# A change to a kernel

A Trainium2 kernel in Tile for eight cores. Each change is traced through the code before it is run; then its result is given, and at the end why.

## The inputs

From the reference program:

~~~python
D_MODEL = 1024
BATCH = 1
SEQ = 1024
DEPTH = 1
CHUNK = 64
N_META = 16
N_SB_HEADS = 8
SB_HEAD_DIM = 64
SB_WIDTH = N_SB_HEADS * SB_HEAD_DIM
CONV_CHANNELS = 512
CONV_KERNEL = 31
MIX_WIDTH = SB_WIDTH + CONV_CHANNELS
IN_COLS = 3 * SB_WIDTH + 2 * CONV_CHANNELS
D_FF = ((8 * D_MODEL // 3 + 255) // 256) * 256
QUERY_BLOCK = 128
EPS = 1e-6
kernel_name = "hybrid_stickbreak_conformer_conv_block"
_drawn_inputs = setup_float32
def setup_float32(seed: int = 0) -> dict:
    key = jax.random.key(0)
    ks = jax.random.split(key, 16)
    f32 = jnp.float32
    nrm = lambda k, shape, s: jax.random.normal(k, shape, f32) * s
    return {
        "x": jax.random.normal(ks[0], (BATCH, SEQ, D_MODEL), f32),
        "meta_tokens": nrm(ks[1], (N_META, D_MODEL), 1.0),
        "mix_norm_g": 1.0 + nrm(ks[2], (DEPTH, D_MODEL), 0.02),
        "w_in": nrm(ks[3], (DEPTH, D_MODEL, IN_COLS), D_MODEL ** -0.5),
        "conv_dw_w": nrm(ks[4], (DEPTH, CONV_KERNEL, CONV_CHANNELS), CONV_KERNEL ** -0.5),
        "conv_dw_b": nrm(ks[5], (DEPTH, CONV_CHANNELS), 0.02),
        "conv_ln_g": 1.0 + nrm(ks[6], (DEPTH, CONV_CHANNELS), 0.02),
        "conv_ln_b": nrm(ks[7], (DEPTH, CONV_CHANNELS), 0.02),
        "w_out": nrm(ks[8], (DEPTH, MIX_WIDTH, D_MODEL), MIX_WIDTH ** -0.5),
        "ffn_norm_g": 1.0 + nrm(ks[9], (DEPTH, D_MODEL), 0.02),
        "w_gate": nrm(ks[10], (DEPTH, D_MODEL, D_FF), D_MODEL ** -0.5),
        "w_up": nrm(ks[11], (DEPTH, D_MODEL, D_FF), D_MODEL ** -0.5),
        "w_down": nrm(ks[12], (DEPTH, D_FF, D_MODEL), D_FF ** -0.5),
        "final_norm_g": 1.0 + nrm(ks[13], (D_MODEL,), 0.02),
    }
def setup_float32(seed=0):
    import zlib
    import numpy as np
    out = dict(_drawn_inputs(seed))
    spreads = {}
    factors = {'mix_norm_g': 4.137,
     'conv_dw_b': 3.813,
     'conv_ln_g': 15.863,
     'conv_ln_b': 36.056,
     'ffn_norm_g': 4.37,
     'final_norm_g': 20.543}
    for name, (base, spread) in spreads.items():
        noise = np.random.default_rng([zlib.crc32(name.encode()), seed]).standard_normal(out[name].shape)
        drawn = base * np.exp(spread * noise) if base else spread * noise
        out[name] = __import__('jax').numpy.asarray(drawn.astype(out[name].dtype))
    for name, factor in factors.items():
        out[name] = (out[name] * factor).astype(out[name].dtype)
    return out
def setup_inputs():
    return {k: jnp.asarray(v).astype(jnp.bfloat16) for k, v in setup_float32(0).items()}
~~~

## The kernel

This version passes the check below.

~~~python
import concourse.bass as bass
import concourse.tile as tile
from concourse import mybir
from concourse.kernels.custom_comms.mesh import tile_mesh_alltoall_device
from concourse.libnrt import PhysicalAddress, get_dma_mask_from_physical
from concourse.replica_groups import logical_to_physical_core_id
BF = mybir.dt.bfloat16
F32 = mybir.dt.float32
AF = mybir.ActivationFunctionType
OP = mybir.AluOpType
GROUPS = [list(range(8))]
EPS = 1e-6
D = 1024
KT = 8
NT = 1040
FF = 2816
NEG = -1.0e30
def input_shard_spec():
    ax = ("core_a", "core_b", "hbm")
    return {
        "x": (None, ax, None),
        "conv_dw_w": (None, None, ax),
        "conv_dw_b": (None, ax),
    }
def kernel(tc, ins, outs):
    nc = tc.nc
    out = outs[0]
    x = ins["x"][0]
    meta = ins["meta_tokens"]
    SZ = 190 * 1024
    with tc.sbuf_pool(name="s", bufs=1) as sp, tc.psum_pool(name="ps", bufs=1) as psum:
        WG, WU, WD, WO = 0, 45056, 90112, 135168
        R2 = WO + 16384
        class Region:
            def __init__(self, base, end):
                self.at, self.end = base, end
            def size(self, shape, dt):
                n = 1
                for k in shape[1:]:
                    n *= k
                n *= 4 if dt == F32 else 2
                return -(-n // 32) * 32
            def tile(self, shape, dt, name):
                n = self.size(shape, dt)
                t = sp.tile(shape, dt, name=name, offset=self.at, bufs=1)
                self.at += n
                assert self.at <= self.end, (name, self.at)
                return t
            def ring(self, shape, dt, name, bufs):
                n = self.size(shape, dt)
                base = self.at
                self.at += n * bufs
                assert self.at <= self.end, (name, self.at)
                cnt = [0]
                def get():
                    i = cnt[0]
                    cnt[0] += 1
                    return sp.tile(shape, dt, name=f"{name}_{i}", offset=base + (i % bufs) * n)
                return get
        C = Region(R2, SZ)
        xown = C.tile([128, D], BF, "xown")
        ident = C.tile([128, 128], BF, "ident")
        ones = C.tile([128, 1], BF, "ones")
        mhalf = C.tile([128, 1], F32, "mhalf")
        scr = C.tile([128, 2], F32, "scr")
        gfb = C.tile([128, 8], BF, "gfb")
        gf = C.tile([128, 8], F32, "gf")
        lnG = C.tile([128, 512], BF, "lnG")
        lnB = C.tile([128, 512], BF, "lnB")
        gm = C.tile([128, KT], BF, "gm")
        glb = C.tile([128, D], BF, "glb")
        apk = C.tile([128, 4, 128], BF, "apk")
        cmx = C.tile([128, 4, 128], BF, "cmx")
        R3 = C.at
        B = Region(R3, SZ)
        A = Region(WD, WD + 45056)
        hmA = B.tile([128, 4, 128], BF, "hmA")
        hmB = B.tile([128, 4, 128], BF, "hmB")
        OMS = B.at
        hallA = B.tile([128, 8, 4, 128], BF, "hallA")
        hallB = B.tile([128, 8, 4, 128], BF, "hallB")
        win = B.tile([128, KT, 5, 64], BF, "win")
        hmeta = B.tile([128, KT, 16], BF, "hmeta")
        sgring = B.ring([64, 512], F32, "sg", 2)
        mt = B.tile([16, D], BF, "mt")
        mxs = B.tile([16, D], BF, "mxs")
        print("proj end", B.at, SZ, flush=True)
        junk = sp.tile([128, D], BF, name="junk", offset=WD + 32000)
        xs = sp.tile([128, D], BF, name="xs", offset=WD + 34048)
        qT = A.tile([128, D], BF, "qT")
        kT = A.tile([128, NT], BF, "kT")
        vsb = A.tile([128, 9, 64], BF, "vsb")
        U = A.tile([128, 15 + NT // 2], BF, "U")
        sw = A.tile([128, 16, 2, 64], BF, "sw")
        mask = A.tile([128, 128], BF, "mask")
        i2 = A.tile([128, 64], BF, "i2")
        dw = A.tile([31, 2, 64], BF, "dw")
        w2 = A.tile([128, 32], BF, "w2")
        dwb = A.tile([128, 1], BF, "dwb")
        dwbf = A.tile([128, 1], F32, "dwbf")
        sm = A.tile([128, 8], F32, "sm")
        sm2 = A.tile([128, 8], F32, "sm2")
        st6 = A.tile([128, 6], F32, "st6")
        mv = A.tile([128, 4], F32, "mv")
        omring = A.ring([128, NT + 1], F32, "om", 3)
        wring = A.ring([128, NT], BF, "w", 2)
        wTring = A.ring([128, 9, 128], BF, "wT", 2)
        apay = A.tile([128, 8, 64], BF, "apay")
        arecv = A.tile([128, 8, 64], BF, "arecv")
        cpay = A.tile([64, 8, 128], BF, "cpay")
        crecv = A.tile([64, 8, 128], BF, "crecv")
        cn = A.tile([128, 512], BF, "cn")
        cn0 = A.tile([128, 512], F32, "cn0")
        ysg = A.tile([128, 4, 128], F32, "ysg")
        wsrc = A.tile([128, 512], BF, "wsrc")
        print("att end", A.at, WD + 45056, flush=True)
        wo = sp.tile([128, KT, D], BF, name="wo", offset=WO)
        wg = sp.tile([128, KT, FF], BF, name="wg", offset=WG)
        wu = sp.tile([128, KT, FF], BF, name="wu", offset=WU)
        chunks = [(i * 512, min(512, FF - i * 512)) for i in range(6)]
        region = tc.manual_schedule()
        region.__enter__()
        if True:
            uses = {}
            def bank(name, shape, dt, *banks):
                k = uses.get(banks, 0)
                uses[banks] = k + 1
                return psum.tile(shape, dt, name=f"{name}_{banks[0]}_{k}", offset=2048 * banks[k % len(banks)])
            qk = [bank("qk", [128, 512], F32, g) for g in range(2)]
            ccp = [bank("cc", [128, 512], F32, 2 + g) for g in range(2)]
            def rstd(dst, tmp, src, n):
                nc.gpsimd.tensor_scalar(tmp, src, EPS, None, op0=OP.add)
                nc.gpsimd.tensor_tensor(out=dst, in0=tmp, in1=mhalf[:n], op=OP.pow)
            wos = ins["w_out"][0].rearrange("(kt p) n -> p kt n", p=128)
            wgs = ins["w_gate"][0].rearrange("(kt p) n -> p kt n", p=128)
            wus = ins["w_up"][0].rearrange("(kt p) n -> p kt n", p=128)
            wlist = []
            for kt in (4, 5, 6, 7, 0, 1, 2, 3):
                wlist.append((wo[:, kt], wos[:, kt], wo[:, kt, 0:1]))
            for (o, n) in chunks:
                for dst, src in ((wg, wgs), (wu, wus)):
                    step = 4 if n < 512 else 1 if o < 1536 else 2
                    for k in range(0, KT, step):
                        wlist.append((dst[:, k : k + step, o : o + n], src[:, k : k + step, o : o + n], dst[:, k, o : o + 1]))
            wpos = [0]
            def weights(upto):
                for d, s, _ in wlist[wpos[0] : upto]:
                    nc.sync.dma_start(out=d, in_=s)
                wpos[0] = max(wpos[0], upto)
            def hold(src, copy):
                g = wlist[wpos[0]][2]
                copy(g[0 : src.shape[0]], src)
            if True:
                nc.sync.dma_start(out=xown[:], in_=x[:, :])
                nc.scalar.dma_start(out=mt[:], in_=meta[:, :])
                nc.scalar.dma_start(out=gm[:], in_=ins["mix_norm_g"][0].rearrange("(kt p) -> p kt", p=128), allow_slow_non_contiguous=True)
                pid = nc.partition_id()
                win_src = ins["w_in"][0].rearrange("(kt p) (f e) -> p kt f e", p=128, f=5)
                for f in range(5):
                    nc.sync.dma_start(out=win[:, :, f], in_=win_src[:, :, f, bass.ds(pid * 64, 64)])
                nc.vector.memset(wsrc[:], 0.0)
                nc.vector.memset(scr[:], 0.0)
                nc.vector.memset(mhalf[:], -0.5)
                nc.vector.memset(ones[:], 1.0)
                nc.vector.memset(mask[:], 0.0)
                nc.vector.memset(w2[:], 0.0)
                nc.vector.memset(U[:, 0:15], 0.0)
                nc.vector.memset(qT[64:128], 0.0)
                nc.vector.memset(kT[64:128], 0.0)
                nc.vector.memset(vsb[:, 0], 0.0)
                nc.scalar.activation(scr[:, 1:2], scr[:, 0:1], AF.Sigmoid)
                nc.gpsimd.memset(ident[:], 1.0)
                nc.gpsimd.affine_select(ident[:], ident[:], pattern=[[1, 128]], compare_op=OP.is_equal, fill=0.0, base=0, channel_multiplier=-1)
                for k in range(2):
                    nc.gpsimd.dma_start(out=dw[:, k], in_=ins["conv_dw_w"][0])
                dwb_src = ins["conv_dw_b"][0].rearrange("(c o) -> c o", o=1)
                nc.gpsimd.dma_start(out=dwb[0:64], in_=dwb_src, allow_slow_non_contiguous=True)
                nc.scalar.activation(junk[:], xown[:], AF.Square, scale=1.0 / 32.0, accum_out=sm[:, 0:1])
                nc.scalar.activation(junk[:16], mt[:], AF.Square, scale=1.0 / 32.0, accum_out=sm2[:16, 0:1])
                rstd(sm[:, 2:3], sm[:, 1:2], sm[:, 0:1], 128)
                warm = bank("warm", [128, 512], F32, 4)
                def warmup(n):
                    for _ in range(n):
                        nc.tensor.matmul(warm[:], lhsT=wsrc[:, 0:128], rhs=wsrc[:], start=True, stop=True)
                warmup(10)
                hps = []
                for half in range(2):
                    hp = bank("hp", [128, 4, 128], BF, 6 + half)
                    hps.append(hp)
                    s = slice(half * 512, half * 512 + 512)
                    nc.vector.tensor_scalar(xs[:, s], xown[:, s], sm[:, 2:3], None, op0=OP.mult)
                    for k in range(4):
                        kt = half * 4 + k
                        nc.tensor.transpose(hp[:, k], xs[:, kt * 128 : (kt + 1) * 128], ident[:])
                for hp, dst in zip(hps, (hmA, hmB)):
                    nc.vector.tensor_copy(dst[:], hp[:])
                with tc.collective(replica_groups=GROUPS, shared_outs=[hallA[:], hallB[:]], sems=2) as cc:
                    s0, s1 = cc.sems
                    cc.remote_dma_broadcast_einops(hallA[:].rearrange("p r k t -> p r (k t)"), hmA[:].rearrange("p k t -> p (k t)"), remote_sem=s0, repeat="R p f -> S p R f")
                    cc.remote_dma_broadcast_einops(hallB[:].rearrange("p r k t -> p r (k t)"), hmB[:].rearrange("p k t -> p (k t)"), remote_sem=s1, repeat="R p f -> S p R f")
                    hold(hmB[:, 0, 0:1], nc.vector.tensor_copy)
                    warmup(8)
                    rstd(sm2[:16, 2:3], sm2[:16, 1:2], sm2[:16, 0:1], 16)
                    for f in range(2):
                        nc.vector.tensor_tensor(out=win[:, :, f], in0=win[:, :, f], in1=gm[:].unsqueeze(2).broadcast_to([128, KT, 64]), op=OP.mult)
                    nc.vector.tensor_scalar(mxs[:], mt[:], sm2[:16, 2:3], None, op0=OP.mult)
                    mp = bank("mp", [128, KT, 16], BF, 5)
                    for kt in range(KT):
                        nc.tensor.transpose(mp[:, kt], mxs[:, kt * 128 : (kt + 1) * 128], ident[:16, :16])
                    wt = bank("wt", [128, 32], BF, 4)
                    nc.tensor.transpose(wt[:, 0:31], dw[:].rearrange("j a c -> j (a c)"), ident[0:31, 0:31])
                    warm = bank("warm", [128, 512], F32, 7)
                    warmup(8)
                    nc.vector.tensor_copy(hmeta[:], mp[:])
                    nc.vector.tensor_copy(i2[0:64], ident[0:64, 0:64])
                    nc.vector.tensor_copy(i2[64:128], ident[64:128, 64:128])
                    nc.vector.tensor_copy(w2[0:64, 1:32], wt[0:64, 0:31])
                    nc.vector.tensor_copy(w2[64:128, 0:31], wt[64:128, 0:31])
                    for f in range(2, 5):
                        nc.vector.tensor_tensor(out=win[:, :, f], in0=win[:, :, f], in1=gm[:].unsqueeze(2).broadcast_to([128, KT, 64]), op=OP.mult)
                    weights(56)
                    nc.gpsimd.affine_select(mask[:], mask[:], pattern=[[-1, 128]], compare_op=OP.is_gt, fill=NEG, base=0, channel_multiplier=1)
                    for p2 in range(2):
                        st = 1 - p2
                        w2v = w2[:].rearrange("p (d two) -> p d two", two=2)[:, :, st : st + 1]
                        nc.gpsimd.tensor_tensor(
                            out=sw[:, :, p2, :],
                            in0=i2[:].unsqueeze(1).broadcast_to([128, 16, 64]),
                            in1=w2v.broadcast_to([128, 16, 64]),
                            op=OP.mult,
                        )
                    nc.gpsimd.dma_start(out=dwb[64:128], in_=dwb_src, allow_slow_non_contiguous=True)
                    nc.gpsimd.dma_start(out=lnG[:], in_=ins["conv_ln_g"][0:1, :].broadcast_to([128, 512]))
                    nc.gpsimd.dma_start(out=lnB[:], in_=ins["conv_ln_b"][0:1, :].broadcast_to([128, 512]))
                    nc.gpsimd.dma_start(out=gfb[:], in_=ins["ffn_norm_g"][0].rearrange("(kt p) -> p kt", p=128), allow_slow_non_contiguous=True)
                    nc.gpsimd.dma_start(out=glb[:], in_=ins["final_norm_g"].rearrange("(o n) -> o n", o=1).broadcast_to([128, D]))
                    nc.gpsimd.tensor_copy(dwbf[:], dwb[:])
                    nc.gpsimd.tensor_copy(gf[:], gfb[:])
                    cc.wait_inc(s0, 16, acquire=[hallA[:]])
                    cc.wait_inc(s1, 16, acquire=[hallB[:]])
            def hseg(kt, g):
                src = hallA if kt < 4 else hallB
                return src[:, 4 * g : 4 * g + 4, kt % 4, :]
            def htile(kt, r):
                src = hallA if kt < 4 else hallB
                return src[:, r, kt % 4, :]
            def wcol(kt, f):
                return win[:, kt, f : f + 2].rearrange("p a b -> p (a b)")
            def mm(out_, kt, f, rhs):
                nc.tensor.matmul(out_, lhsT=wcol(kt, f), rhs=rhs, start=kt == 0, stop=kt == KT - 1)
            def gate(src, n, s0):
                sg = sgring()
                nc.scalar.activation(sg[:, :n], src[64:128], AF.Sigmoid)
                def mul():
                    for p in range(2):
                        nc.vector.tensor_tensor(
                            out=U[p * 64 : (p + 1) * 64, 15 + s0 : 15 + s0 + n // 2],
                            in0=src[0:64].rearrange("c (s two) -> c s two", two=2)[:, :, p],
                            in1=sg[:, :n].rearrange("c (s two) -> c s two", two=2)[:, :, p],
                            op=OP.mult,
                        )
                return mul
            for g in range(2):
                for kt in range(4):
                    mm(qk[g][:], kt, 0, hseg(kt, g))
            mq = bank("mq", [128, 3, 64], F32, 5)
            for kt in range(KT):
                mm(mq[:, 0, 0:16], kt, 0, hmeta[:, kt])
            for kt in range(KT):
                nc.tensor.matmul(mq[:16, 1, :], lhsT=hmeta[:, kt], rhs=win[:, kt, 2], start=kt == 0, stop=kt == KT - 1)
            for kt in range(KT):
                mm(mq[:, 2, 0:16], kt, 3, hmeta[:, kt])
            nc.vector.tensor_copy(kT[0:64, 0:16], mq[64:128, 0, 0:16])
            nc.vector.tensor_copy(vsb[:16, 0], mq[:16, 1, :])
            gate(mq[:, 2, 0:16], 16, 0)()
            def project_conv(g, lo, hi):
                for kt in range(lo, hi):
                    mm(ccp[g][:], kt, 3, hseg(kt, g))
            project_conv(0, 0, 4)
            for g in (1, 0):
                for kt in range(4, 8):
                    mm(qk[g][:], kt, 0, hseg(kt, g))
            nc.vector.tensor_copy(kT[0:64, 528:1040], qk[1][64:128])
            nc.vector.tensor_copy(qT[0:64, 512:1024], qk[1][0:64])
            nc.scalar.copy(kT[0:64, 16:528], qk[0][64:128])
            nc.scalar.copy(qT[0:64, 0:512], qk[0][0:64])
            vp = bank("vp", [128, 8, 64], F32, 7)
            def project_v(lo, hi):
                for r in range(lo, hi):
                    for kt in range(KT):
                        nc.tensor.matmul(vp[:, r], lhsT=htile(kt, r), rhs=win[:, kt, 2], start=kt == 0, stop=kt == KT - 1)
            project_v(4, 8)
        if True:
            st = {}
            def scores(i):
                W = 144 + 128 * i
                nch = -(-W // 512)
                if i >= 5:
                    om = omring()
                else:
                    om = sp.tile([128, W + 1], F32, name=f"oms{i}", offset=OMS + sum(-(-(145 + 128 * j) // 8) * 32 for j in range(i)))
                st[i] = om
                cb = [W * c // nch for c in range(nch + 1)]
                nc.vector.memset(om[:, W : W + 1], 1.0)
                for c in reversed(range(nch)):
                    a, b = cb[c], cb[c + 1]
                    z = bank("z", [128, 512], F32, 1, 0)
                    last = c == nch - 1
                    nc.tensor.matmul(z[:, : b - a], lhsT=qT[:, 128 * i : 128 + 128 * i], rhs=kT[:, a:b], start=True, stop=not last)
                    if last:
                        nc.tensor.matmul(z[:, b - a - 128 : b - a], lhsT=ident[:], rhs=mask[:], start=False, stop=True)
                    nc.scalar.activation(om[:, a:b], z[:, : b - a], AF.Sigmoid, scale=-0.125)
            def sticks(i):
                W = 144 + 128 * i
                om = st[i]
                omr = om[:, 0:W][:, ::-1]
                nc.vector.tensor_tensor_scan(out=omr, data0=omr, data1=omr, initial=1.0, op0=OP.mult, op1=OP.bypass)
                w = wring()
                st[i] = w
                nc.vector.tensor_tensor(out=w[:, :W], in0=om[:, 1 : W + 1], in1=om[:, 0:W], op=OP.subtract)
            def flip(i):
                w = st[i]
                if i == 7:
                    tp = psum.tile([128, 9, 128], BF, name="tpw_7", offset=2048 * 4)
                else:
                    tp = bank("tpw", [128, KT, 128], BF, 4, 5)
                for j in range(i + 1):
                    nc.tensor.transpose(tp[:, j], w[:, 16 + 128 * j : 144 + 128 * j], ident[:])
                nc.tensor.transpose(tp[:, i + 1], w[:, 0:128], ident[:])
                wT = wTring()
                st[i] = wT
                nc.scalar.copy(wT[:, 0 : i + 2], tp[:, 0 : i + 2])
            def values(i):
                wT = st[i]
                av = bank("av", [128, 64], F32, 6, 7)
                for j in range(i + 1):
                    nc.tensor.matmul(av[:], lhsT=wT[:, j], rhs=vsb[:, j + 1], start=j == 0, stop=False)
                nc.tensor.matmul(av[:], lhsT=wT[:, i + 1], rhs=vsb[:, 0], start=False, stop=True)
                nc.scalar.copy(apay[:, i], av[:])
            def conv(cv, lo, hi):
                for d in range(lo, hi):
                    nc.tensor.matmul(cv[:], lhsT=sw[:, d].rearrange("p a b -> p (a b)"), rhs=U[:, d + 8 : d + 8 + 512], start=d == 0, stop=d == 15)
            def conv_send(cv):
                for p in range(2):
                    nc.scalar.activation(
                        cpay[:].rearrange("c r (s two) -> c (r s) two", two=2)[:, :, p],
                        cv[p * 64 : (p + 1) * 64],
                        AF.Identity,
                        bias=dwbf[p * 64 : (p + 1) * 64],
                    )
                tile_mesh_alltoall_device(tc, crecv[:], cpay[:], replica_groups=GROUPS)
            def conv_norm():
                ct = bank("ct", [128, 512], BF, 3)
                for c in range(8):
                    nc.tensor.transpose(ct[:, c * 64 : (c + 1) * 64], crecv[:, c], ident[0:64, 0:64])
                nc.vector.bn_stats(st6[:], ct[:])
                nc.vector.bn_aggr(mv[:, 0:2], st6[:])
                rstd(mv[:, 3:4], mv[:, 2:3], mv[:, 1:2], 128)
                return ct
            def conv_affine(ct):
                nc.vector.scalar_tensor_tensor(cn0[:], in0=ct[:], scalar=mv[:, 0:1], in1=lnG[:], op0=OP.subtract, op1=OP.mult)
                nc.vector.scalar_tensor_tensor(cn[:], in0=cn0[:], scalar=mv[:, 3:4], in1=lnB[:], op0=OP.mult, op1=OP.add)
            def conv_silu():
                ctb = bank("ctb", [128, 4, 128], BF, 2)
                for j in range(4):
                    nc.tensor.transpose(ctb[:, j], cn[:, j * 128 : (j + 1) * 128], ident[:])
                nc.scalar.activation(ysg[:], ctb[:], AF.Sigmoid)
                nc.vector.tensor_tensor(out=cmx[:], in0=ctb[:], in1=ysg[:], op=OP.mult)
            def out_conv(m):
                hm = ho[m // 4][:, m % 4]
                cs = slice(m * 128, (m + 1) * 128)
                nc.tensor.matmul(hm, lhsT=xown[:, cs], rhs=ident[:], start=m % 4 == 0, stop=False)
                for j in range(4):
                    nc.tensor.matmul(hm, lhsT=wo[:, 4 + j, cs], rhs=cmx[:, j], start=False, stop=False)
            scores(7)
            sticks(7)
            project_conv(0, 4, 8)
            mul0 = gate(ccp[0][:], 512, 8)
            mul0()
            scores(6)
            project_conv(1, 0, 8)
            project_v(0, 4)
            nc.scalar.copy(vsb[:, 1:9], vp[:])
            mul1 = gate(ccp[1][:], 512, 264)
            mul1()
            scores(5)
            sticks(6)
            flip(7)
            cv = bank("cv", [128, 512], F32, 2)
            conv(cv, 0, 5)
            scores(4)
            values(7)
            conv(cv, 5, 10)
            sticks(5)
            flip(6)
            conv(cv, 10, 13)
            scores(3)
            values(6)
            conv(cv, 13, 16)
            conv_send(cv)
            sticks(4)
            scores(2)
            flip(5)
            scores(1)
            scores(0)
            sticks(3)
            values(5)
            flip(4)
            sticks(2)
            values(4)
            flip(3)
            ct = conv_norm()
            sticks(1)
            values(3)
            flip(2)
            conv_affine(ct)
            sticks(0)
            values(2)
            flip(1)
            values(1)
            flip(0)
            conv_silu()
            ho = [bank("ho", [128, 4, 128], F32, 2 + i) for i in range(2)]
            values(0)
            hold(apay[:, 0, 0:1], nc.scalar.copy)
            tile_mesh_alltoall_device(tc, arecv[:], apay[:], replica_groups=GROUPS)
            nc.scalar.activation(scr[:, 1:2], ysg[:, 3, 0:1], AF.Silu)
            for m in range(8):
                out_conv(m)
            ap = bank("ap", [128, 4, 128], BF, 4)
            for j in range(4):
                nc.tensor.transpose(ap[:, j], arecv[:, 2 * j : 2 * j + 2].rearrange("p a b -> p (a b)"), ident[:])
            nc.vector.tensor_copy(apk[:], ap[:])
            weights(len(wlist))
            F = Region(R3, SZ)
            hT = F.tile([128, 8, 128], BF, "hT")
            hTr = F.tile([128, 8, 128], BF, "hTr")
            sq = F.tile([128, 8, 128], BF, "sq")
            aT = F.tile([128, 22, 128], BF, "aT")
            oL = F.tile([128, 512], BF, "oL")
            oR = F.tile([128, 512], BF, "oR")
            t0 = F.tile([128, 512], F32, "t0")
            junk2 = F.tile([128, 512], BF, "junk2")
            ms = F.tile([128, 4], F32, "ms")
            ms3 = F.tile([128, 6], F32, "ms3")
            slr = F.ring([128, 512], F32, "sl", 2)
            ar = F.ring([128, 512], BF, "a", 2)
            for m in range(8):
                hm = ho[m // 4][:, m % 4]
                for j in range(4):
                    nc.tensor.matmul(hm, lhsT=wo[:, j, m * 128 : (m + 1) * 128], rhs=apk[:, j], start=False, stop=j == 3 and m % 4 == 3)
                if m % 4 == 3:
                    nc.vector.tensor_tensor(out=hT[:, m - 3 : m + 1], in0=ho[m // 4][:], in1=gf[:, m - 3 : m + 1].unsqueeze(2).broadcast_to([128, 4, 128]), op=OP.mult)
                    nc.scalar.activation(sq[:, m - 3 : m + 1], ho[m // 4][:], AF.Square, scale=1.0 / 32.0)
                    nc.scalar.copy(hTr[:, m - 3 : m + 1], ho[m // 4][:])
        if True:
            wd = sp.tile([128, 22, D], BF, name="wd", offset=WD)
            wds = ins["w_down"][0].rearrange("(f p) n -> p f n", p=128)
            for i in range(2):
                s = slice(i * 512, (i + 1) * 512)
                for f in range(0, 22, 2):
                    nc.sync.dma_start(out=wd[:, f : f + 2, s], in_=wds[:, f : f + 2, s])
            ss = bank("ss", [128, 1], F32, 2)
            def up(ci):
                o, n = chunks[ci]
                g = bank("g", [128, 512], F32, 0, 1)
                u = bank("u", [128, 512], F32, 4, 5)
                for kt in range(KT):
                    nc.tensor.matmul(g[:, :n], lhsT=hT[:, kt], rhs=wg[:, kt, o : o + n], start=kt == 0, stop=kt == KT - 1)
                if ci == 0:
                    for m in range(8):
                        nc.tensor.matmul(ss[:], lhsT=sq[:, m], rhs=ones[:], start=m == 0, stop=m == 7)
                    nc.vector.tensor_scalar(ms[:, 2:3], ss[:], EPS, None, op0=OP.add)
                    nc.gpsimd.tensor_tensor(out=ms[:, 3:4], in0=ms[:, 2:3], in1=mhalf[:], op=OP.pow)
                for kt in range(KT):
                    nc.tensor.matmul(u[:, :n], lhsT=hT[:, kt], rhs=wu[:, kt, o : o + n], start=kt == 0, stop=kt == KT - 1)
                sl, a = slr(), ar()
                nc.scalar.activation(sl[:, :n], g[:, :n], AF.Silu, scale=ms[:, 3:4])
                nc.vector.scalar_tensor_tensor(a[:, :n], in0=u[:, :n], scalar=ms[:, 3:4], in1=sl[:, :n], op0=OP.mult, op1=OP.mult)
                return a
            def flip(ci, a):
                n = chunks[ci][1]
                tp = bank("tpa", [128, 4, 128], BF, 6, 7)
                nf = n // 128
                for j in range(nf):
                    nc.tensor.transpose(tp[:, j], a[:, j * 128 : (j + 1) * 128], ident[:])
                nc.vector.tensor_copy(aT[:, ci * 4 : ci * 4 + nf], tp[:, :nf])
            prev = None
            for ci in range(6):
                a = up(ci)
                if prev is not None:
                    flip(ci - 1, prev)
                prev = a
            dn = [bank("dn", [128, 512], F32, 2 + i) for i in range(2)]
            for i in range(2):
                for m in range(4):
                    nc.tensor.matmul(dn[i][:, m * 128 : (m + 1) * 128], lhsT=hTr[:, i * 4 + m], rhs=ident[:], start=m == 0, stop=False)
                for f in range(22):
                    if i == 0 and f == 20:
                        flip(5, prev)
                    nc.tensor.matmul(dn[i][:], lhsT=aT[:, f], rhs=wd[:, f, i * 512 : (i + 1) * 512], start=False, stop=f == 21)
                nc.scalar.activation(junk2[:], dn[i][:], AF.Square, scale=1.0 / 32.0, accum_out=ms3[:, i : i + 1])
                if i == 0:
                    nc.vector.tensor_tensor(out=t0[:], in0=dn[0][:], in1=glb[:, 0:512], op=OP.mult)
            nc.vector.scalar_tensor_tensor(ms3[:, 2:3], in0=ms3[:, 0:1], scalar=EPS, in1=ms3[:, 1:2], op0=OP.add, op1=OP.add)
            nc.gpsimd.tensor_tensor(out=ms3[:, 3:4], in0=ms3[:, 2:3], in1=mhalf[:], op=OP.pow)
            nc.scalar.activation(oL[:], t0[:], AF.Copy, scale=ms3[:, 3:4])
            nc.vector.scalar_tensor_tensor(oR[:], in0=dn[1][:], scalar=ms3[:, 3:4], in1=glb[:, 512:1024], op0=OP.mult, op1=OP.mult)
            region.__exit__(None, None, None)
            parts = [oL, oR]
            every = [sp.tile([128, 7, 512], BF, name=f"every{i}", offset=WO + 7168 * i) for i in range(2)]
            with tc.collective(replica_groups=GROUPS, shared_outs=[e[:] for e in every], sems=14) as cc:
                for arm in tc.SwitchCoreId([mybir.EngineType.Pool], n=128):
                    rank = arm.logical % 8
                    first = arm.logical - rank
                    to = logical_to_physical_core_id(first, arm.node_id_4)
                    if rank:
                        pa = PhysicalAddress.from_phys(to, node_id=arm.node_id_4)
                        for i in range(2):
                            cc.remote_dma(
                                every[i][:, rank - 1],
                                parts[i][:],
                                remote_sem=cc.sems[i * 7 + rank - 1],
                                pid=pa.pnc,
                                routing_id=pa.rid,
                                dma_engine_mask=get_dma_mask_from_physical(int(arm) % 128, to),
                            )
                    else:
                        cc.wait_entry_barrier(synchronizes=[e[:] for e in every])
                        for i in range(2):
                            for r in range(1, 8):
                                src = logical_to_physical_core_id(first + r, arm.node_id_4)
                                n = bin(get_dma_mask_from_physical(src, to)).count("1")
                                cc.wait_inc(cc.sems[i * 7 + r - 1], n, acquire=[every[i][:, r - 1]])
            for i in range(2):
                nc.sync.dma_start(out=out[0, 0:128, i * 512 : (i + 1) * 512], in_=parts[i][:])
            with tc.If(pid == 0):
                for i in range(2):
                    for r in range(1, 8):
                        eng = nc.sync if r % 2 else nc.scalar
                        eng.dma_start(out=out[0, r * 128 : (r + 1) * 128, i * 512 : (i + 1) * 512], in_=every[i][:, r - 1])
~~~

## The check

Each version is built for the chip and then run in the instruction-level simulator with its race detector on. The run must end, and the outputs must be finite and agree with the reference within bounds. A version can fail by a data race, a semaphore race, a deadlock, NaN or inf, wrong values, a read of memory that it has not written, or a refusal by the build. The simulator fills memory that was never written with NaN and refuses most reads of bytes that still belong to an earlier tile. Tile gives a tile its slot at its first write; tiles of one tag take their slots in the order in which the code first writes them, while other ready work may be reordered; a deadlock over slots is found when the kernel is built.

## Change 1, to the kernel above

~~~diff
--- before.py
+++ after.py
@@ -118,6 +118,7 @@
         wg = sp.tile([128, KT, FF], BF, name="wg", offset=WG)
         wu = sp.tile([128, KT, FF], BF, name="wu", offset=WU)
         chunks = [(i * 512, min(512, FF - i * 512)) for i in range(6)]
+        ET = mybir.EngineType
         region = tc.manual_schedule()
         region.__enter__()
         if True:
@@ -150,11 +151,12 @@
             def hold(src, copy):
                 g = wlist[wpos[0]][2]
                 copy(g[0 : src.shape[0]], src)
-            if True:
+            with tc.collective(replica_groups=GROUPS, shared_outs=[hallA[:], hallB[:]], sems=2) as cc:
+                s0, s1 = cc.sems
                 nc.sync.dma_start(out=xown[:], in_=x[:, :])
                 nc.scalar.dma_start(out=mt[:], in_=meta[:, :])
                 nc.scalar.dma_start(out=gm[:], in_=ins["mix_norm_g"][0].rearrange("(kt p) -> p kt", p=128), allow_slow_non_contiguous=True)
-                pid = nc.partition_id()
+                pid = nc.sync.partition_id()
                 win_src = ins["w_in"][0].rearrange("(kt p) (f e) -> p kt f e", p=128, f=5)
                 for f in range(5):
                     nc.sync.dma_start(out=win[:, :, f], in_=win_src[:, :, f, bass.ds(pid * 64, 64)])
@@ -175,9 +177,11 @@
                     nc.gpsimd.dma_start(out=dw[:, k], in_=ins["conv_dw_w"][0])
                 dwb_src = ins["conv_dw_b"][0].rearrange("(c o) -> c o", o=1)
                 nc.gpsimd.dma_start(out=dwb[0:64], in_=dwb_src, allow_slow_non_contiguous=True)
-                nc.scalar.activation(junk[:], xown[:], AF.Square, scale=1.0 / 32.0, accum_out=sm[:, 0:1])
-                nc.scalar.activation(junk[:16], mt[:], AF.Square, scale=1.0 / 32.0, accum_out=sm2[:16, 0:1])
-                rstd(sm[:, 2:3], sm[:, 1:2], sm[:, 0:1], 128)
+                nc.scalar.activation(junk[:, 0:576], xown[:, 0:576], AF.Square, scale=1.0 / 32.0, accum_out=sm[:, 0:1])
+                nc.vector.scalar_tensor_tensor(junk[:, 576:1024], in0=xown[:, 576:1024], scalar=1.0 / 1024.0, in1=xown[:, 576:1024], op0=OP.mult, op1=OP.mult, accum_out=sm[:, 3:4])
+                nc.vector.scalar_tensor_tensor(sm[:, 1:2], in0=sm[:, 0:1], scalar=EPS, in1=sm[:, 3:4], op0=OP.add, op1=OP.add)
+                nc.gpsimd.tensor_tensor(out=sm[:, 2:3], in0=sm[:, 1:2], in1=mhalf[:], op=OP.pow)
+                nc.scalar.activation(mxs[:], mt[:], AF.Square, scale=1.0 / 32.0, accum_out=sm2[:16, 0:1])
                 warm = bank("warm", [128, 512], F32, 4)
                 def warmup(n):
                     for _ in range(n):
@@ -194,8 +198,7 @@
                         nc.tensor.transpose(hp[:, k], xs[:, kt * 128 : (kt + 1) * 128], ident[:])
                 for hp, dst in zip(hps, (hmA, hmB)):
                     nc.vector.tensor_copy(dst[:], hp[:])
-                with tc.collective(replica_groups=GROUPS, shared_outs=[hallA[:], hallB[:]], sems=2) as cc:
-                    s0, s1 = cc.sems
+                if True:
                     cc.remote_dma_broadcast_einops(hallA[:].rearrange("p r k t -> p r (k t)"), hmA[:].rearrange("p k t -> p (k t)"), remote_sem=s0, repeat="R p f -> S p R f")
                     cc.remote_dma_broadcast_einops(hallB[:].rearrange("p r k t -> p r (k t)"), hmB[:].rearrange("p k t -> p (k t)"), remote_sem=s1, repeat="R p f -> S p R f")
                     hold(hmB[:, 0, 0:1], nc.vector.tensor_copy)
@@ -218,7 +221,7 @@
                     nc.vector.tensor_copy(w2[64:128, 0:31], wt[64:128, 0:31])
                     for f in range(2, 5):
                         nc.vector.tensor_tensor(out=win[:, :, f], in0=win[:, :, f], in1=gm[:].unsqueeze(2).broadcast_to([128, KT, 64]), op=OP.mult)
-                    weights(56)
+                    weights(32)
                     nc.gpsimd.affine_select(mask[:], mask[:], pattern=[[-1, 128]], compare_op=OP.is_gt, fill=NEG, base=0, channel_multiplier=1)
                     for p2 in range(2):
                         st = 1 - p2
@@ -276,20 +279,19 @@
             def project_conv(g, lo, hi):
                 for kt in range(lo, hi):
                     mm(ccp[g][:], kt, 3, hseg(kt, g))
-            project_conv(0, 0, 4)
+            project_conv(0, 0, 2)
             for g in (1, 0):
                 for kt in range(4, 8):
                     mm(qk[g][:], kt, 0, hseg(kt, g))
             nc.vector.tensor_copy(kT[0:64, 528:1040], qk[1][64:128])
-            nc.vector.tensor_copy(qT[0:64, 512:1024], qk[1][0:64])
-            nc.scalar.copy(kT[0:64, 16:528], qk[0][64:128])
-            nc.scalar.copy(qT[0:64, 0:512], qk[0][0:64])
+            nc.scalar.copy(qT[0:64, 896:1024], qk[1][0:64, 384:512])
+            nc.vector.tensor_copy(kT[0:64, 16:528], qk[0][64:128])
             vp = bank("vp", [128, 8, 64], F32, 7)
             def project_v(lo, hi):
                 for r in range(lo, hi):
                     for kt in range(KT):
                         nc.tensor.matmul(vp[:, r], lhsT=htile(kt, r), rhs=win[:, kt, 2], start=kt == 0, stop=kt == KT - 1)
-            project_v(4, 8)
+            project_v(4, 6)
         if True:
             st = {}
             def scores(i):
@@ -304,26 +306,31 @@
                 nc.vector.memset(om[:, W : W + 1], 1.0)
                 for c in reversed(range(nch)):
                     a, b = cb[c], cb[c + 1]
-                    z = bank("z", [128, 512], F32, 1, 0)
+                    z = bank("z", [128, 512], F32, 6, 5)
                     last = c == nch - 1
                     nc.tensor.matmul(z[:, : b - a], lhsT=qT[:, 128 * i : 128 + 128 * i], rhs=kT[:, a:b], start=True, stop=not last)
                     if last:
                         nc.tensor.matmul(z[:, b - a - 128 : b - a], lhsT=ident[:], rhs=mask[:], start=False, stop=True)
                     nc.scalar.activation(om[:, a:b], z[:, : b - a], AF.Sigmoid, scale=-0.125)
-            def sticks(i):
+            def sticks(i, cuts=(), between=None):
                 W = 144 + 128 * i
                 om = st[i]
-                omr = om[:, 0:W][:, ::-1]
-                nc.vector.tensor_tensor_scan(out=omr, data0=omr, data1=omr, initial=1.0, op0=OP.mult, op1=OP.bypass)
+                hi = W
+                for lo in (*cuts, 0):
+                    omr = om[:, lo:hi][:, ::-1]
+                    nc.vector.tensor_tensor_scan(out=omr, data0=omr, data1=omr, initial=om[:, hi : hi + 1] if hi < W else 1.0, op0=OP.mult, op1=OP.bypass)
+                    hi = lo
+                if between:
+                    between()
                 w = wring()
                 st[i] = w
                 nc.vector.tensor_tensor(out=w[:, :W], in0=om[:, 1 : W + 1], in1=om[:, 0:W], op=OP.subtract)
             def flip(i):
                 w = st[i]
                 if i == 7:
-                    tp = psum.tile([128, 9, 128], BF, name="tpw_7", offset=2048 * 4)
+                    tp = psum.tile([128, 9, 128], BF, name="tpw_7", offset=0)
                 else:
-                    tp = bank("tpw", [128, KT, 128], BF, 4, 5)
+                    tp = bank("tpw", [128, KT, 128], BF, 0, 1)
                 for j in range(i + 1):
                     nc.tensor.transpose(tp[:, j], w[:, 16 + 128 * j : 144 + 128 * j], ident[:])
                 nc.tensor.transpose(tp[:, i + 1], w[:, 0:128], ident[:])
@@ -332,7 +339,7 @@
                 nc.scalar.copy(wT[:, 0 : i + 2], tp[:, 0 : i + 2])
             def values(i):
                 wT = st[i]
-                av = bank("av", [128, 64], F32, 6, 7)
+                av = bank("av", [128, 64], F32, 4, 7)
                 for j in range(i + 1):
                     nc.tensor.matmul(av[:], lhsT=wT[:, j], rhs=vsb[:, j + 1], start=j == 0, stop=False)
                 nc.tensor.matmul(av[:], lhsT=wT[:, i + 1], rhs=vsb[:, 0], start=False, stop=True)
@@ -348,6 +355,8 @@
                         AF.Identity,
                         bias=dwbf[p * 64 : (p + 1) * 64],
                     )
+                hold(cpay[:, 0, 1:2], nc.scalar.copy)
+                weights(46)
                 tile_mesh_alltoall_device(tc, crecv[:], cpay[:], replica_groups=GROUPS)
             def conv_norm():
                 ct = bank("ct", [128, 512], BF, 3)
@@ -366,48 +375,50 @@
                     nc.tensor.transpose(ctb[:, j], cn[:, j * 128 : (j + 1) * 128], ident[:])
                 nc.scalar.activation(ysg[:], ctb[:], AF.Sigmoid)
                 nc.vector.tensor_tensor(out=cmx[:], in0=ctb[:], in1=ysg[:], op=OP.mult)
+            def out_residual(m):
+                nc.tensor.matmul(ho[m // 4][:, m % 4], lhsT=xown[:, m * 128 : (m + 1) * 128], rhs=ident[:], start=m % 4 == 0, stop=False)
             def out_conv(m):
                 hm = ho[m // 4][:, m % 4]
                 cs = slice(m * 128, (m + 1) * 128)
-                nc.tensor.matmul(hm, lhsT=xown[:, cs], rhs=ident[:], start=m % 4 == 0, stop=False)
                 for j in range(4):
                     nc.tensor.matmul(hm, lhsT=wo[:, 4 + j, cs], rhs=cmx[:, j], start=False, stop=False)
             scores(7)
-            sticks(7)
-            project_conv(0, 4, 8)
+            sticks(7, cuts=(693, 346))
+            project_conv(0, 2, 8)
             mul0 = gate(ccp[0][:], 512, 8)
             mul0()
+            nc.scalar.copy(qT[0:64, 512:896], qk[1][0:64, 0:384])
+            nc.scalar.copy(qT[0:64, 0:512], qk[0][0:64])
             scores(6)
             project_conv(1, 0, 8)
+            mul1 = gate(ccp[1][:], 512, 264)
+            scores(5)
+            project_v(6, 8)
+            sticks(6, between=mul1)
+            flip(7)
+            cv = bank("cv", [128, 512], F32, 2)
+            scores(4)
+            conv(cv, 0, 8)
+            sticks(5)
+            flip(6)
+            conv(cv, 8, 16)
+            conv_send(cv)
             project_v(0, 4)
             nc.scalar.copy(vsb[:, 1:9], vp[:])
-            mul1 = gate(ccp[1][:], 512, 264)
-            mul1()
-            scores(5)
-            sticks(6)
-            flip(7)
-            cv = bank("cv", [128, 512], F32, 2)
-            conv(cv, 0, 5)
-            scores(4)
+            scores(3)
             values(7)
-            conv(cv, 5, 10)
-            sticks(5)
-            flip(6)
-            conv(cv, 10, 13)
-            scores(3)
             values(6)
-            conv(cv, 13, 16)
-            conv_send(cv)
             sticks(4)
+            flip(5)
             scores(2)
-            flip(5)
             scores(1)
             scores(0)
+            ho = [bank("ho", [128, 4, 128], F32, 5 + i) for i in range(2)]
+            values(5)
             sticks(3)
-            values(5)
             flip(4)
+            values(4)
             sticks(2)
-            values(4)
             flip(3)
             ct = conv_norm()
             sticks(1)
@@ -417,17 +428,18 @@
             sticks(0)
             values(2)
             flip(1)
+            conv_silu()
             values(1)
             flip(0)
-            conv_silu()
-            ho = [bank("ho", [128, 4, 128], F32, 2 + i) for i in range(2)]
+            for m in range(8):
+                out_residual(m)
             values(0)
             hold(apay[:, 0, 0:1], nc.scalar.copy)
             tile_mesh_alltoall_device(tc, arecv[:], apay[:], replica_groups=GROUPS)
             nc.scalar.activation(scr[:, 1:2], ysg[:, 3, 0:1], AF.Silu)
             for m in range(8):
                 out_conv(m)
-            ap = bank("ap", [128, 4, 128], BF, 4)
+            ap = bank("ap", [128, 4, 128], BF, 0)
             for j in range(4):
                 nc.tensor.transpose(ap[:, j], arecv[:, 2 * j : 2 * j + 2].rearrange("p a b -> p (a b)"), ident[:])
             nc.vector.tensor_copy(apk[:], ap[:])
@@ -460,11 +472,11 @@
                 s = slice(i * 512, (i + 1) * 512)
                 for f in range(0, 22, 2):
                     nc.sync.dma_start(out=wd[:, f : f + 2, s], in_=wds[:, f : f + 2, s])
-            ss = bank("ss", [128, 1], F32, 2)
+            ss = bank("ss", [128, 1], F32, 5)
             def up(ci):
                 o, n = chunks[ci]
-                g = bank("g", [128, 512], F32, 0, 1)
-                u = bank("u", [128, 512], F32, 4, 5)
+                g = bank("g", [128, 512], F32, 2, 3)
+                u = bank("u", [128, 512], F32, 0, 1)
                 for kt in range(KT):
                     nc.tensor.matmul(g[:, :n], lhsT=hT[:, kt], rhs=wg[:, kt, o : o + n], start=kt == 0, stop=kt == KT - 1)
                 if ci == 0:
@@ -480,7 +492,7 @@
                 return a
             def flip(ci, a):
                 n = chunks[ci][1]
-                tp = bank("tpa", [128, 4, 128], BF, 6, 7)
+                tp = bank("tpa", [128, 4, 128], BF, 4, 7)
                 nf = n // 128
                 for j in range(nf):
                     nc.tensor.transpose(tp[:, j], a[:, j * 128 : (j + 1) * 128], ident[:])
@@ -491,7 +503,8 @@
                 if prev is not None:
                     flip(ci - 1, prev)
                 prev = a
-            dn = [bank("dn", [128, 512], F32, 2 + i) for i in range(2)]
+            root = nc.partition_id(engines=[ET.SP, ET.Activation])
+            dn = [bank("dn", [128, 512], F32, 5 + i) for i in range(2)]
             for i in range(2):
                 for m in range(4):
                     nc.tensor.matmul(dn[i][:, m * 128 : (m + 1) * 128], lhsT=hTr[:, i * 4 + m], rhs=ident[:], start=m == 0, stop=False)
@@ -504,9 +517,10 @@
                     nc.vector.tensor_tensor(out=t0[:], in0=dn[0][:], in1=glb[:, 0:512], op=OP.mult)
             nc.vector.scalar_tensor_tensor(ms3[:, 2:3], in0=ms3[:, 0:1], scalar=EPS, in1=ms3[:, 1:2], op0=OP.add, op1=OP.add)
             nc.gpsimd.tensor_tensor(out=ms3[:, 3:4], in0=ms3[:, 2:3], in1=mhalf[:], op=OP.pow)
-            nc.scalar.activation(oL[:], t0[:], AF.Copy, scale=ms3[:, 3:4])
+            nc.vector.tensor_scalar(oL[:], t0[:], ms3[:, 3:4], None, op0=OP.mult)
             nc.vector.scalar_tensor_tensor(oR[:], in0=dn[1][:], scalar=ms3[:, 3:4], in1=glb[:, 512:1024], op0=OP.mult, op1=OP.mult)
-            region.__exit__(None, None, None)
+            nc.sync.dma_start(out=out[0, 0:128, 0:512], in_=oL[:])
+            nc.scalar.dma_start(out=out[0, 0:128, 512:1024], in_=oR[:])
             parts = [oL, oR]
             every = [sp.tile([128, 7, 512], BF, name=f"every{i}", offset=WO + 7168 * i) for i in range(2)]
             with tc.collective(replica_groups=GROUPS, shared_outs=[e[:] for e in every], sems=14) as cc:
@@ -532,10 +546,9 @@
                                 src = logical_to_physical_core_id(first + r, arm.node_id_4)
                                 n = bin(get_dma_mask_from_physical(src, to)).count("1")
                                 cc.wait_inc(cc.sems[i * 7 + r - 1], n, acquire=[every[i][:, r - 1]])
-            for i in range(2):
-                nc.sync.dma_start(out=out[0, 0:128, i * 512 : (i + 1) * 512], in_=parts[i][:])
-            with tc.If(pid == 0):
+            with tc.If(root == 0):
                 for i in range(2):
                     for r in range(1, 8):
                         eng = nc.sync if r % 2 else nc.scalar
                         eng.dma_start(out=out[0, r * 128 : (r + 1) * 128, i * 512 : (i + 1) * 512], in_=every[i][:, r - 1])
+            region.__exit__(None, None, None)
~~~

### Trace

1. Hunks in diff order.
 - `ET` alias.
 - First collective opened before the loads; `pid` on SP only.
 - Sum of squares of `xown` split over ACT/DVE (`junk`, `sm` columns 0, 1, 3); `mt`'s square goes into `mxs`.
 - `weights(56)` becomes 32, then 46 with a second `hold` in `conv_send`.
 - `project_conv(0, 0, 2)`; qk copies re-split; `project_v` split 4-6, 6-8, 0-4.
 - Banks: z 6/5, tpw 0/1 (`tpw_7` at 0), av 4/7, ho 5/6, ap 0, ss 5, g 2/3, u 0/1, tpa 4/7, dn 5/6.
 - `sticks` gets `cuts` and `between`; the attention calls are reordered; `out_residual` is split out.
 - `root` on SP and ACT; `oL` on DVE; out DMAs moved earlier; the region exit moves to the end.

2. Collective and ids. The two broadcasts and both `cc.wait_inc(..., 16, ...)` keep their order inside one `cc`. `pid` feeds only `nc.sync.dma_start(out=win...)`, so an SP-only value suffices. Its other use, `tc.If(pid == 0)`, is now `root`, read on SP and ACT, and the If body issues only from `nc.sync` and `nc.scalar`. Closed on names. How the If and switch behave inside the manual region lies in lines not printed.

3. Sum of squares. ACT covers columns 0:576 with (x/32)², DVE 576:1024 with x·(1/1024)·x. Both accumulate in F32, to `sm` 0 and 3. Column 1 becomes `(sm0 + EPS) + sm3`, and Pool raises it to -0.5 in column 2 before `xs` uses it. The DVE inputs are both `xown` at partition 0, so no quadrants differ. `mxs` gets a dummy square and is rewritten by `tensor_scalar(mxs[:], mt[:], ...)` before its transposes. `sm2` column 0 is written before the later `rstd`. Same value as before.

4. Weights. `wlist` has 8 + 3·16 + 2·8 + 4 = 76 entries, so positions 32 and 46 exist. `hold(cpay[:, 0, 1:2], ...)` writes 64 partitions of entry 32's first column, and that entry's DMA overwrites them. `hold(apay...)` does the same with entry 46. `weights(len(wlist))` loads the rest before `up`. Nothing reads them earlier.

5. qT/kT. `scores(7)` needs qT 896:1024 and kT 0:1040. The first comes from `nc.scalar.copy(qT[0:64, 896:1024], qk[1][0:64, 384:512])`; kT comes from columns 0:16 (mq), 16:528 and 528:1040. `scores(6)` needs 768:896, written by the 512:896 copy just above it. Rows 64:128 are zeroed at the start. Could `tpw_7`, at 2304 bytes spanning banks 0 and 1, hit live qk? All qk reads are coded before `scores(6)`, and `flip(7)` follows. Closed.

6. Cut scan. For i = 7, W = 1040, nch = 3, cb = 0, 346, 693, 1040. Trip one scans 693:1040 reversed with 1.0; trip two scans 346:693 with initial `om[:, 693:694]`, the first scan's last output; trip three scans 0:346 from `om[:, 346:347]`. Each piece is one `activation` chunk, and the carry is not rewritten. The carry is a [128,1] F32 pointer scalar. The Trainium skill says a same-engine read-after-write needs a semaphore; Tile emits one. For other i there is one trip with initial 1.0.

7. PSUM.
 - z takes 6,5,6 for i = 7, then 5,6 for each of 6, 5, 4, 3, then 5, 6, 5: 14 uses, with hp and mq finished first. ho's first write is in `out_residual`, after the last z read.
 - av for 7 is in bank 4; av for 6 is in bank 7, after `nc.scalar.copy(vsb[:, 1:9], vp[:])`.
 - ct (3) follows `mul1`'s read of ccp[1]; cv (2) follows `mul0`; ctb follows `conv_send`.
 - ss (5) follows ho[0]'s reads; dn[0] follows ss's read. g and u reuse 2/3 and 0/1 after ctb, ct, tpw and ap.

 The Trainium skill states that a starting matmul clears the bits of its whole bank and quadrants. In ho bank 5, m = 0 clears, m = 1..3 overwrite, and `out_conv` adds; no other group enters 5 or 6 meanwhile. In vp each r finishes before the next starts.

8. Rings. w: 7 slot 0, 6 slot 1, 5 slot 0 after `flip(7)`, 4 slot 1 after `flip(6)`, 3 slot 0 after `flip(5)`. wT: flip 7 and 6 fill both slots, and `values(7)`, `values(6)` precede `flip(5)`. Later pairs alternate the same way. sg: mq slot 0, mul0 slot 1, mul1 slot 0, after mq's multiply. `mul1` runs inside `sticks(6)`, before `conv(cv, 0, 8)` reads U.

9. Is hallA still needed when small om tiles cover it? OMS is hallA's base; hallA is 8192 bytes, 1024 per r. Sizes are 608, 1120, 1632, 2144, 2656 for i = 0..4, so om4 lies at 5504..8160 and om3 at 3360..5504. `scores(4)` is now coded before `project_v(0, 4)`, which reads hallA r = 0..3, bytes 0..4095. om4 covers only r = 5..7, whose last readers, `project_v(4, 6)` and `project_v(6, 8)`, come earlier. `scores(3)`, the first to touch r = 3, stands after `project_v(0, 4)`. So no needed byte is overwritten.

10. Could om4 instead have to wait for the whole hallA tile, and does that close a cycle? The waiters would be the DVE memset and ACT's `scores(4)` activations. PE's path to `project_v(0, 4)` is: z for i = 4 (needs `scores(5)` activations, earlier on ACT), conv 0-8 (U from `mul1`, earlier on DVE), `flip(6)` (w from `sticks(6)`, before the memset on DVE, and bank 0 freed by `flip(7)`'s copy, before those activations on ACT), conv 8-16, then the V matmuls. None needs the blocked instructions, so the engine queues have no cycle even then. An allocator that insisted on the whole tile's release in program order would be a different matter; the printed lines do not decide that.

11. Tail. `oL` on DVE reads t0 and the ms3 scalar, the same product as before. The out DMAs read oL and oR after their writes. `every` overlays wo, whose last reads are in the apk loop; `shared_outs` covers the remote writes, and the `acquire` waits precede the If's reads. Row blocks 0:128 and r·128 are disjoint.

12. Weighing. No value, bank or carry fault was found. The riskiest new access is om4's first write over part of hallA before `project_v(0, 4)`. It closes on bytes, 5504 and up against 4095 and below, and the queues close no cycle. What remains uncertain is tile ownership at that overlay and control flow inside the manual region. The forecast is a pass, with moderate confidence.

Verdict before the run: it passes the check (chance of passing: 64 in 100).

### Result

The version passed the check.

## Why change 1 passed

A near version deadlocked:

~~~text
concourse.bass_interp.DeadlockException: Deadlock detected!
Tile z_1_0_375 (needed by I-376, InstMatmult from kernel.py::311) is waiting for a slot of tag 'offset=2048 bytes=2048 bufs=1 align_bytes=32' of pool 'ps' (bufs=1); all of that tag's slots are held by qk_1_0_152.
If the tiles on a line above must be live at the same time, raise bufs= for their tag or give some of them another tag.
If tiles on the same bytes must be live at the same time, give one of them other bytes, for example with offset= or a larger ring window.
Core 0, ins I-377, InstMatmult from kernel.py::313 deadlocked waiting for instruction I-376, InstMatmult from kernel.py::311 to start in instruction I-377
[cut]
~~~

From that version to this one (the hunks that bear on the fault; 6 others are left out):

~~~diff
--- before.py
+++ after.py
@@ -307,5 +307,5 @@
                 for c in reversed(range(nch)):
                     a, b = cb[c], cb[c + 1]
-                    z = bank("z", [128, 512], F32, 1, 0)
+                    z = bank("z", [128, 512], F32, 6, 5)
                     last = c == nch - 1
                     nc.tensor.matmul(z[:, : b - a], lhsT=qT[:, 128 * i : 128 + 128 * i], rhs=kT[:, a:b], start=True, stop=not last)
@@ -329,7 +329,7 @@
                 w = st[i]
                 if i == 7:
-                    tp = psum.tile([128, 9, 128], BF, name="tpw_7", offset=2048 * 4)
+                    tp = psum.tile([128, 9, 128], BF, name="tpw_7", offset=0)
                 else:
-                    tp = bank("tpw", [128, KT, 128], BF, 4, 5)
+                    tp = bank("tpw", [128, KT, 128], BF, 0, 1)
                 for j in range(i + 1):
                     nc.tensor.transpose(tp[:, j], w[:, 16 + 128 * j : 144 + 128 * j], ident[:])
~~~

The place most easily broken is the first z of `scores(7)` while part of qk is still unread. In the near version z came from `bank("z", [128, 512], F32, 1, 0)`, so its first tile took bank 1, where `qk[1]` still lived. The message says so: `z_1_0_375` waits for a slot of the bufs=1 tag at offset 2048, held by `qk_1_0_152`.

qk[1] cannot be released until `nc.scalar.copy(qT[0:64, 512:896], qk[1][0:64, 0:384])`, which stands after `scores(7)`; the copy of `qk[0]` stands there too. Under the manual schedule the z matmul cannot give way to code behind it. On ACT, the sigmoids of `scores(7)` that wait for z precede those copies, so the cycle likely closes there; the [cut] message does not print it.

This version takes z from banks 6 and 5. Their earlier tiles, hp and mq, have all their readers coded before `scores(7)`. Banks 0 and 1 next go to `tpw_7` at offset 0 and the later tpw tiles, first written after both qk copies. The deciding rule comes from the message and the code: a one-slot tile's last reader must not have to wait, through its engine's queue or its inputs, for an instruction that needs that slot.

On a chip. No chip run of this version is shown, and a pass in the simulator leaves that open.

The trace in hindsight. Step 5 decided it with step 7: qk's last reads stand before `scores(6)`, its banks are next taken in `flip(7)`, and z starts in 6 and 5 after hp and mq. Step 5 asked only about `tpw_7`, not what the late copies would do to z in bank 1.

Step 7's "ss (5) follows ho[0]'s reads; dn[0] follows ss's read" holds. Its 14 z uses recount: 3+2+2+2+2+1+1+1. Step 4's 76 and step 9's bytes also recount. Step 9 misnames one reader: the last to read r = 5 of `hallA` is `project_conv(1, 0, 8)`, through `hseg(kt, 1)` for kt below 4, not `project_v(4, 6)`. It too is coded before `scores(4)`, so the step's conclusion holds.

Steps 2 and 10 left open control flow in the manual region and ownership of the overlaid `hallA` bytes; the pass settles both for the simulator. Step 10 stopped at an unprinted allocator rule.

To carry over. When copies out of a one-slot PSUM tile are moved behind later work under a manual schedule, check that no instruction ahead of them, on any engine they queue behind, needs a tile in that same bank.
